# A change to a kernel

A Trainium2 kernel in raw Bass. Each change is traced through the code before it is run; then its result is given, and at the end why.

## The inputs

From the reference program:

~~~python
D_MODEL = 1024
BATCH = 1
SEQ = 256
DEPTH = 2
N_HEADS = 16
N_KV_HEADS = 4
HEAD_DIM = D_MODEL // N_HEADS
KV_GROUP = N_HEADS // N_KV_HEADS
QKV_DIM = (N_HEADS + 2 * N_KV_HEADS) * HEAD_DIM
SCALE = HEAD_DIM ** -0.5
GRID_W = 64
ROPE_THETA = 10000.0
ROPE_AXIS_DIM = HEAD_DIM // 2
Q_BLOCK = 128
WINDOW = 128
N_MIXERS = 2
N_REL_BUCKETS = 32
REL_MAX_DIST = 128
N_GROUPS = 4
EXPERTS_PER_GROUP = 4
N_EXPERTS = N_GROUPS * EXPERTS_PER_GROUP
TOP_K_IN_GROUP = 2
D_EXPERT = D_MODEL // 2
NORM_EPS = 1e-6
NEG_INF = -1e30
kernel_name = 'hybrid_axial_window_gqa_hier_moe_encoder'
_drawn_inputs = setup_inputs
def setup_inputs(seed: int = 0) -> dict:
    key = jax.random.key(seed)
    ks = jax.random.split(key, 16)
    f32 = jnp.float32
    nrm = lambda k, shape, scale: jax.random.normal(k, shape, f32) * scale
    return {
        'x': nrm(ks[0], (BATCH, SEQ, D_MODEL), 1.0),
        'ln_mix': 1.0 + nrm(ks[1], (DEPTH, D_MODEL), 0.02),
        'w_qkv': nrm(ks[2], (DEPTH, D_MODEL, QKV_DIM), D_MODEL ** -0.5),
        'q_norm': 1.0 + nrm(ks[3], (DEPTH, HEAD_DIM), 0.02),
        'k_norm': 1.0 + nrm(ks[4], (DEPTH, HEAD_DIM), 0.02),
        'w_o': nrm(ks[5], (DEPTH, N_HEADS * HEAD_DIM, D_MODEL), (N_HEADS * HEAD_DIM) ** -0.5),
        'rel_bias': nrm(ks[6], (N_HEADS, N_REL_BUCKETS), 0.5),
        'sinks': nrm(ks[7], (DEPTH // N_MIXERS, N_HEADS), 0.5),
        'ln_ffn': 1.0 + nrm(ks[8], (DEPTH, D_MODEL), 0.02),
        'w_group': nrm(ks[9], (DEPTH, D_MODEL, N_GROUPS), D_MODEL ** -0.5),
        'w_expert': nrm(ks[10], (DEPTH, D_MODEL, N_EXPERTS), D_MODEL ** -0.5),
        'w1': nrm(ks[11], (DEPTH, N_EXPERTS, D_MODEL, D_EXPERT), D_MODEL ** -0.5),
        'w3': nrm(ks[12], (DEPTH, N_EXPERTS, D_MODEL, D_EXPERT), D_MODEL ** -0.5),
        'w2': nrm(ks[13], (DEPTH, N_EXPERTS, D_EXPERT, D_MODEL), D_EXPERT ** -0.5),
    }
def setup_inputs(seed=0):
    import zlib
    import numpy as np
    out = dict(_drawn_inputs(seed))
    spreads = {}
    factors = {'ln_mix': 8.0, 'q_norm': 3.485, 'k_norm': 8.0, 'sinks': 8.0}
    for name, (base, spread) in spreads.items():
        noise = np.random.default_rng([zlib.crc32(name.encode()), seed]).standard_normal(out[name].shape)
        drawn = base * np.exp(spread * noise) if base else spread * noise
        out[name] = __import__('jax').numpy.asarray(drawn.astype(out[name].dtype))
    for name, factor in factors.items():
        out[name] = (out[name] * factor).astype(out[name].dtype)
    return out
~~~

## The kernel

This version passes the check below. Parts that the changes do not touch are left out, as marked.

~~~python
from contextlib import ExitStack
import concourse.bass as bass
import numpy as np
from concourse import mybir
F32 = mybir.dt.float32
I32 = mybir.dt.int32
ALU = mybir.AluOpType
ACT = mybir.ActivationFunctionType
AX = mybir.AxisListType.X
P = 128
D = 1024
SEQ = 256
TT = SEQ // P
KB = D // P
DEPTH = 2
HEADS, KV_HEADS, HD = 16, 4, 64
NQ, NKV = HEADS * HD, KV_HEADS * HD
SCALE = HD ** -0.5
EPS = 1e-6
NEG = -1e30
WINDOW = 128
BUCKETS = 32
GROUPS, PER_GROUP = 4, 4
EXPERTS = GROUPS * PER_GROUP
DE = 512
FB = DE // P
PAIRS = EXPERTS // 2
SLOTS = 32
ROUNDS = P // SLOTS
QUARTERS = 4
UNIT = 4096
LOGITS = GROUPS + EXPERTS
REL = 2 * SEQ
STEPS = 2 * TT
SLICES = 2 * STEPS
DUOS = 2 * SLICES
def shape_constants():
    i = np.arange(P)
    ident = np.eye(P, dtype=np.float32)
    before = (i[:, None] < i[None, :]).astype(np.float32)
# ... lines 41 to 43 left out
    half = HD // 4
# ... lines 45 to 61 left out
def encoder(nc, x, ln_mix, w_qkv, q_norm, k_norm, w_o, rel_bias, sinks, ln_ffn, w_group, w_expert,
            w1, w3, w2, table, spread, out):
    with ExitStack() as ctx:
        def sb(name, shape, dt=F32):
            return ctx.enter_context(nc.sbuf_tensor(name, shape, dt))
        def sem(name):
            return ctx.enter_context(nc.semaphore(name))
        x_sb = sb("x_sb", [P, TT, D])
# ... lines 70 to 72 left out
        TABLE = table.shape[1]
        consts = sb("consts", [P, TABLE])
        ones = sb("ones", [P, P])
        ropet = sb("ropet", [P, 2, 2, TT, HD])
        wr = sb("wr", [P, KB, LOGITS])
        gqk = sb("gqk", [P, DEPTH, 2, HD])
        gains = sb("gains", [P, 2 * DEPTH, KB])
        sink = sb("sink", [P, HEADS])
        stat = sb("stat", [P, 127])
        posm = sb("posm", [P, TT, EXPERTS])
        comb = sb("comb", [P, TT, EXPERTS])
        flag = sb("flag", [P, DEPTH], I32)
        ps = ctx.enter_context(nc.psum_tensor("ps", [P, 8, 512], F32))
        bias_dram = nc.dram_tensor("bias_rows", (HEADS, REL), F32, kind="Internal").ap()
        o = 0
        ident, o = consts[:, o:o + P], o + P
        flip, o = consts[:, o:o + P], o + P
        before, o = consts[:, o:o + P], o + P
# ... lines 91 to 94 left out
        def w13_view(unit):
            return unit.rearrange("p (e k f) -> p e k f", e=2, k=KB // 2)
        def w2_view(unit):
            return unit.rearrange("p (e k f) -> p e k f", e=2, k=FB // 2)
        def ring_w13(which, kh):
            return w13_view(ring[:, 2 * which + kh, :])
        def ring_w2(kh):
            return w2_view(ring[:, 4 + kh, :])
        wqkv = [attw[:, u, :].rearrange("p (k f) -> p k f", k=KB) for u in range(3)]
        wo = attw[:, 3:5, :].rearrange("p u f -> p (u f)").rearrange("p (b f) -> p b f", b=KB)
        def odd_w13(which, kh):
            return w13_view(attw[:, 2 * which + kh, :])
        def odd_w2(kh):
            return ring_w2(1) if kh else w2_view(attw[:, 4, :])
# ... lines 109 to 125 left out
        xg = work[:, 0:2048].rearrange("p (k c) -> p k c", k=KB)
        y_sb = work[:, 2048:3072]
        h_sb = work[:, 3072:3584]
        hT = work[:, 3584:4096].rearrange("p (k s) -> p k s", k=FB)
        ropet_flat = ropet.rearrange("p w c t d -> p (w c t d)")
        pg = ropet_flat[:, 0:256].rearrange("p (t e s) -> p t e s", t=TT, e=PER_GROUP)
        pc = ropet_flat[:, 256:384].rearrange("p (t e s) -> p t e s", t=TT, e=2)
        pcT = ropet_flat[:, 384:512]
        rt = [work[:, 2048 + 64 * n:2112 + 64 * n] for n in range(14)]
        top_at = work[:, 3840:3840 + 8 * 2 * TT].bitcast(mybir.dt.uint32)
        ssq, ms, root, rstd, log = stat[:, 0:2], stat[:, 2:4], stat[:, 4:6], stat[:, 6:8], stat[:, 103:105]
        near = stat[:, 105:107]
        ms_r2 = stat[:, 8:10]
# ... lines 139 to 165 left out
        logits_done, exp_in, exp_out, sel_ready = sem("logits_done"), sem("exp_in"), sem("exp_out"), sem("sel_ready")
        pos_done, routed, flag_ready = sem("pos_done"), sem("routed"), sem("flag_ready")
        tile_summed = sem("tile_summed")
        seeded, x_scaled = sem("seeded"), sem("x_scaled")
        moe_out_dve, moe_out_act = sem("moe_out_dve"), sem("moe_out_act")
        dve_step, act_step = sem("dve_step"), sem("act_step")
        class MoeSems:
            def __init__(self, tag, credit):
                self.pg_built = sem(tag + "pg_built")
                self.pc_built = sem(tag + "pc_built")
                self.gathered = sem(tag + "gathered")
                self.xg_copied = sem(tag + "xg_copied")
                self.pc_turned = sem(tag + "pc_turned")
                self.pct_copied = sem(tag + "pct_copied")
                self.w13_used = sem(tag + "w13_used")
                self.silu_done = sem(tag + "silu_done")
                self.h_ready = sem(tag + "h_ready")
                self.ht_done = sem(tag + "ht_done")
                self.ht_copied = sem(tag + "ht_copied")
                self.w2_used = sem(tag + "w2_used")
                self.y0_copied = sem(tag + "y0_copied")
                self.y1_copied = sem(tag + "y1_copied")
                self.scattered = sem(tag + "scattered")
                self.credit = credit
        main = MoeSems("m_", 0)
        extra = [MoeSems(f"x{L}_", 1) for L in range(DEPTH)]
        extra_landed = [sem(f"extra_landed{L}") for L in range(DEPTH)]
        SMALL = 16 * 5
        first_banks = (6, 7, 5, 4)
        w1v = w1.rearrange("l (q e) (h k p) f -> l q h e p k f", e=2, h=2, p=P)
        w3v = w3.rearrange("l (q e) (h k p) f -> l q h e p k f", e=2, h=2, p=P)
        w2v = w2.rearrange("l (q e) (h k p) f -> l q h e p k f", e=2, h=2, p=P)
        def duo_place(u):
            step, b = divmod(u, 4)
            a, tt = divmod(step, 2)
            return tt, 8 * a + 4 * (b % 2) + 2 * (b // 2)
        def more_rounds(eng, L):
            eng.wait_ge(flag_ready, L + 1)
            return eng.value_load(flag[0:1, L:L + 1], min_val=0, max_val=1)
        block = ctx.enter_context(nc.Block())
        @block.sync
        def _(sp):
            def load_wqkv(L, u):
                c = (NQ, 0, 512)[u]
                src = w_qkv[L].rearrange("(k p) f -> p k f", p=P)[:, :, c:c + 512]
                if u == 0:
                    for kh in range(2):
                        sp.dma_start(wqkv[u][:, 4 * kh:4 * kh + 4, :], src[:, 4 * kh:4 * kh + 4, :]).then_inc(wkv_landed[kh], 16)
                else:
                    sp.dma_start(wqkv[u], src).then_inc(wq_landed[u - 1], 16)
            def load_wo(L, a):
                wov = w_o[L].rearrange("(a c j d) f -> c d a j f", a=2, c=2, j=4)
                for c in range(2):
                    sp.dma_start(wo[HD * c:HD * c + HD, 4 * a:4 * a + 4, :], wov[c, :, a]).then_inc(wo_landed, 16)
            def load_unit(L, pair, u, landed, dst=None):
                view = (w1v, w3v, w2v)[u // 2]
                if dst is None:
                    dst = ring_w2(u % 2) if u >= 4 else ring_w13(u // 2, u % 2)
                for e in range(2):
                    sp.dma_start(dst[:, e], view[L, pair, u % 2, e]).then_inc(landed, 16)
            def load_even(L, pair, us):
                for u in us:
                    load_unit(L, pair, u, even_landed[u])
            def load_odd(L, pair, us):
                for u in us:
                    load_unit(L, pair, u, odd_landed[u], odd_w2(0) if u == 4 else odd_w13(u // 2, u % 2))
            def load_over(L, i):
                n = PAIRS * L + i
                load_pair = load_odd if i % 2 else load_even
                def load_last():
                    sp.wait_ge(main.w2_used, 3 * n + 3)
                    load_unit(L, i + 1, 5, last_landed)
                for u in range(4):
# ... lines 239 to 243 left out
                if i + 2 < PAIRS:
                    sp.wait_ge(main.w2_used, 3 * n + 1)
                    load_pair(L, i + 2, (4,))
                if i < 2:
                    load_last()
            xv = x.rearrange("b (t p) d -> p (b t) d", p=P)
            sp.dma_start(x_sb[:, 0, :], xv[:, 0, :]).then_inc(x_landed[0], 16)
            sp.dma_start(gain_rows[0:DEPTH * KB, :], ln_mix.rearrange("l (k p) -> (l k) p", p=P)).then_inc(turn_landed, 16)
            sp.dma_start(rel_rows, rel_bias).then_inc(turn_landed, 16)
            sp.dma_start(x_sb[:, 1, :], xv[:, 1, :]).then_inc(x_landed[1], 16)
            load_wqkv(0, 0)
            load_wqkv(0, 1)
# ... lines 256 to 262 left out
            for L in range(DEPTH):
# ... lines 264 to 275 left out
                if L + 1 < DEPTH:
# ... lines 277 to 282 left out
                    sp.wait_ge(main.w13_used, 4 * n)
                    sp.wait_ge(main.w2_used, 3 * n - 2)
                    for a in range(2):
                        load_wo(L + 1, a)
                with sp.If(more_rounds(sp, L) > 0):
                    with sp.Fori(0, ROUNDS - 1) as r:
                        with sp.Fori(0, PAIRS) as i:
                            sp.wait_ge(extra[L].w2_used, r * (3 * PAIRS) + 3 * i + 1)
                            for u in range(6):
                                load_unit(L, i, u, extra_landed[L])
# ... lines 293 to 297 left out
            for tt in range(TT):
                if tt == 0:
                    sp.wait_ge(moe_out_dve, 2 * DEPTH)
                else:
                    sp.wait_ge(moe_out_act, 2 * DEPTH)
                sp.dma_start(out.rearrange("b (t p) d -> p (b t) d", p=P)[:, tt, :],
                             x_sb[:, tt, :]).then_inc(out_written, 16)
            sp.wait_ge(out_written, 16 * TT)
        @block.gpsimd
        def _(pool):
            def load_router(L):
                pool.dma_start(wr[:, :, 0:GROUPS], w_group[L].rearrange("(k p) g -> p k g", p=P)).then_inc(wr_landed, 16)
                pool.dma_start(wr[:, :, GROUPS:LOGITS], w_expert[L].rearrange("(k p) g -> p k g", p=P)).then_inc(wr_landed, 16)
            for L in range(DEPTH):
                for w, g in enumerate((q_norm, k_norm)):
                    pool.dma_start(gqk[:, L, w, :], g[L:L + 1, :].broadcast_to([P, HD])).then_inc(small_landed, 16)
            pool.dma_start(sink[:, :], sinks.broadcast_to([P, HEADS])).then_inc(small_landed, 16)
            load_router(0)
            def scale_probs(L, u):
                pool.wait_ge(rc_ready, DUOS * L + u + 1)
                for h in range(2):
                    last = pool.tensor_scalar(prob[:, u % 4, h, :], prob[:, u % 4, h, :], rc[:, u % 4, h:h + 1], None, ALU.mult)
                last.then_inc(p_ready, 1)
            def load_bias(u):
                b = u % 4
                tt, h = duo_place(u)
                if u >= 4:
                    pool.wait_ge(max_ready, DUOS + u - 3)
                start = h * REL + P - P * tt
                tile = bass.AP(tensor=bias_dram.tensor, offset=start, ap=[[1, P], [REL, 2], [1, SEQ]])
                pool.dma_start(bias_sb[b], tile).then_inc(bias_landed[b], 16)
            for u in range(DUOS):
                scale_probs(0, u)
            pool.wait_ge(logits_done, 1)
            load_router(1)
            pool.wait_ge(bias_written, 16)
            pool.wait_ge(qkv_done, 6 * (DEPTH - 1) + 1)
            for u in range(4):
                load_bias(u)
# ... lines 337 to 341 left out
        def _(act):
            act.dma_start(consts[:, :], table).then_inc(table_landed, 16)
            act.dma_start(gain_rows[DEPTH * KB:2 * DEPTH * KB, :],
                          ln_ffn.rearrange("l (k p) -> (l k) p", p=P)).then_inc(turn_landed, 16)
            act.dma_start(spread_sb, spread).then_inc(spread_landed, 16)
            def square_x(n):
# ... lines 348 to 361 left out
                act.wait_ge(ms_log, n + 1)
                act.activation(root, log, ACT.Exp, scale=-0.5).then_inc(root_ready, 1)
            for L in range(DEPTH):
                act.preload_act_table_set("natural_log_exp_and_others")
                square_x(2 * L)
                if L == 0:
                    act.wait_ge(bias_made, 1)
                    act.copy(bias_rows, ps[0:HEADS, 3, 0:REL]).then_inc(bias_copied, 1)
                def square_heads(g):
                    w = KV_HEADS * HD if g < 2 else 512
                    act.wait_ge(qkv_done, 6 * L + g + 1)
                    if 6 * L + g:
                        act.wait_ge(hms_ready, 6 * L + g)
                    act.activation(sq[:, 0:w], ps[:, g, 0:w], ACT.Square).then_inc(sq_done, 1)
                def inverse_head_rms(g):
                    nh = KV_HEADS if g < 2 else 8
                    act.wait_ge(hms_ready, 6 * L + g + 1)
                    act.activation(hl[:, 0:nh], hm[:, 0:nh], ACT.Ln).then_inc(hms_log, 1)
                    act.wait_ge(hms_log, 6 * L + g + 1)
                    act.activation(hr[:, 0:nh], hl[:, 0:nh], ACT.Exp, scale=-0.5).then_inc(hroot_ready, 1)
                def copy_k():
                    act.wait_ge(turned, 5 * L + 1)
                    act.copy(kT.rearrange("p a t -> p (a t)"), ps[:, 6, :]).then_inc(turn_copied, 1)
                def copy_q(n):
                    a, tt = divmod(n, 2)
                    act.wait_ge(turned, 5 * L + 2 + n)
                    act.copy(qT[:, a, tt].rearrange("p j q -> p (j q)"),
                             ps[:, (7, 6, 4, 5)[n], :]).then_inc(turn_copied, 1)
# ... lines 390 to 402 left out
                def copy_probs(u):
                    v, c = divmod(u, 2)
                    act.wait_ge(pt_done, DUOS * L + u + 1)
                    if v >= 2:
                        act.wait_ge(pv_done, SLICES * L + v - 1)
                    act.copy(pT[v % 2][:, c],
                             ps[:, 6, :].rearrange("p (t q) -> p t q", t=TT)).then_inc(pt_copied, 1)
# ... lines 410 to 436 left out
                copy_probs(DUOS - 2)
                copy_probs(DUOS - 1)
                square_x(2 * L + 1)
                act.wait_ge(rstd_ready, 2 * L + 2)
                for tt in range(TT):
                    act.wait_ge(seeded, TT * L + tt + 1)
                    act.activation(x_sb[:, tt, :], x_sb[:, tt, :], ACT.Copy, scale=rstd[:, tt:tt + 1]).then_inc(x_scaled, 1)
                for n in range(2):
                    act.wait_ge(exp_in, 2 * L + n + 1)
                    if n == 0:
                        act.activation(rt[8][:, 0:TT * GROUPS], rt[8][:, 0:TT * GROUPS], ACT.Exp).then_inc(exp_out, 1)
                    else:
                        act.activation(rt[9][:, 0:TT], rt[9][:, 0:TT], ACT.Exp).then_inc(exp_out, 1)
                def moe_pair(m, R, i):
                    n = PAIRS * R + i
                    act.wait_ge(m.w13_used, 4 * n + 2)
                    act.activation(h_sb, ps[:, 6, :], ACT.Silu).then_inc(m.silu_done, 1)
                    act.wait_ge(m.ht_done, n + 1)
                    act.copy(hT.rearrange("p k s -> p (k s)"), ps[:, 6, :]).then_inc(m.ht_copied, 1)
                    act.wait_ge(m.pc_turned, n + 1)
                    act.copy(pcT, ps[:, 5, 0:P]).then_inc(m.pct_copied, 1)
                    act.wait_ge(m.w2_used, 3 * n + 3 + m.credit)
                    for tt in range(TT):
                        for e in range(2):
                            to, of = SLOTS * (2 * tt + e), SLOTS * (2 * e + tt)
                            last = act.copy(y_sb[to:to + SLOTS, 512:1024], ps[of:of + SLOTS, 5, :])
                    last.then_inc(m.y1_copied, 1)
                with act.Fori(0, PAIRS) as i:
                    moe_pair(main, L, i)
                with act.If(more_rounds(act, L) > 0):
                    with act.Fori(0, ROUNDS - 1) as r:
                        with act.Fori(0, PAIRS) as i:
                            moe_pair(extra[L], r, i)
                    act.wait_ge(extra[L].scattered, (ROUNDS - 1) * PAIRS)
                act.wait_ge(main.scattered, PAIRS * (L + 1))
                for half in range(2):
                    act.copy(x_sb[:, 1, 512 * half:512 * half + 512], ps[:, 2 + half, :]).then_inc(moe_out_act, 1)
        @block.vector
        def _(dve):
            steps = [0]
            def step(ins):
                steps[0] += 1
                ins.then_inc(dve_step, 1)
                dve.wait_ge(dve_step, steps[0])
            dve.memset(ones[:, :], 1.0)
            dve.memset(rel_t[BUCKETS:BUCKETS + 1, :], NEG).then_inc(consts_set, 1)
            dve.wait_ge(gains_turned, 1)
            dve.tensor_copy(gains.rearrange("p n k -> p (n k)"), ps[:, 0, 0:2 * DEPTH * KB]).then_inc(gains_ready, 1)
            dve.tensor_copy(rel_t[0:BUCKETS, :], ps[0:BUCKETS, 0, 64:64 + HEADS]).then_inc(gains_ready, 1)
            dve.wait_ge(gains_ready, 2)
            def make_rotary_tables():
                dve.wait_ge(small_landed, SMALL)
                dve.wait_ge(table_landed, 16)
                for w in range(2):
                    g = gqk[:, 0, w, :].rearrange("p (a f s) -> p a f s", a=2, f=2)
                    for tt in range(TT):
                        for f in range(2):
                            dve.tensor_tensor(ropet[:, w, 0, tt, :].rearrange("p (a f s) -> p a f s", a=2, f=2)[:, :, f, :],
                                              g[:, :, f, :], rope_raw[:, 0, tt], ALU.mult)
                            ins = dve.scalar_tensor_tensor(
                                ropet[:, w, 1, tt, :].rearrange("p (a f s) -> p a f s", a=2, f=2)[:, :, f, :],
                                g[:, :, 1 - f, :], -1.0 if f == 0 else 1.0, rope_raw[:, 1, tt], ALU.mult, ALU.mult)
                ins.then_inc(rope_ready, 1)
                step(dve.tensor_tensor(gqk[:, 1, 1, :], gqk[:, 1, 1, :], gqk[:, 1, 0, :], ALU.mult))
            def mean_square(n):
                dve.wait_ge(squared, TT * (n + 1))
                dve.tensor_scalar(ms, ssq, 1.0 / D, EPS, ALU.mult, ALU.add).then_inc(ms_ready, 1)
            def inverse_rms(n):
                dve.wait_ge(root_ready, n + 1)
                step(dve.scalar_tensor_tensor(near, root, -0.5, root, ALU.mult, ALU.mult))
                step(dve.tensor_tensor(near, near, ms, ALU.mult))
                dve.scalar_tensor_tensor(rstd, near, 1.5, root, ALU.add, ALU.mult).then_inc(rstd_ready, 1)
                dve.wait_ge(rstd_ready, n + 1)
            def copy_xt(n, only=None):
                for tt in range(TT) if only is None else [only]:
                    for kh in range(2):
                        dve.wait_ge(xt_done, 4 * n + 2 * tt + kh + 1)
                        g = gains[:, n // 2 + DEPTH * (n % 2), 4 * kh:4 * kh + 4].unsqueeze(2).broadcast_to([P, 4, P])
                        dve.tensor_tensor(xT[:, 4 * kh:4 * kh + 4, P * tt:P * tt + P],
                                          ps[:, 4 + 2 * tt + kh, :].rearrange("p (k q) -> p k q", k=4), g,
                                          ALU.mult).then_inc(xt_copied, 1)
            def head_norm(L, g, only=None):
# ... lines 519 to 531 left out
                def mean_squares():
                    dve.wait_ge(sq_done, 6 * L + g + 1)
                    step(dve.tensor_reduce(hs[:, 0:nh], sq[:, 0:w].rearrange("p (h d) -> p h d", h=nh), AX, ALU.add))
                    dve.tensor_scalar(hm[:, 0:nh], hs[:, 0:nh], ms_r2[:, tt:tt + 1], EPS, ALU.mult, ALU.add).then_inc(hms_ready, 1)
                def rotate(src):
                    which = 0 if part else 1
                    C, S = ropet[:, which, 0, tt, :], ropet[:, which, 1, tt, :]
                    dve.tensor_tensor(heads(t1), heads(src), C.unsqueeze(1).broadcast_to([P, nh, HD]), ALU.mult)
                    split = lambda ap: ap[:, 0:w].rearrange("p (h a f s) -> p h a f s", h=nh, a=2, f=2)
                    Sf = S.rearrange("p (a f s) -> p a f s", a=2, f=2)
                    for f in range(2):
                        for a in range(2):
                            ins = dve.tensor_tensor(split(t2)[:, :, a, f, :], split(src)[:, :, a, 1 - f, :],
                                                    Sf[:, a, f, :].unsqueeze(1).broadcast_to([P, nh, HD // 4]), ALU.mult)
                    step(ins)
                def add_rotated():
                    if part and slot >= 2:
                        dve.wait_ge(turned, 5 * L + slot)
                    dve.tensor_tensor(dst, shaped(t1), shaped(t2), ALU.add).then_inc(qkn_ready, 1)
                def inverse_norms():
                    dve.wait_ge(hroot_ready, 6 * L + g + 1)
                    step(dve.scalar_tensor_tensor(hn[:, 0:nh], hr[:, 0:nh], -0.5, hr[:, 0:nh], ALU.mult, ALU.mult))
                    step(dve.tensor_tensor(hn[:, 0:nh], hn[:, 0:nh], hm[:, 0:nh], ALU.mult))
                    step(dve.scalar_tensor_tensor(hn[:, 0:nh], hn[:, 0:nh], 1.5, hr[:, 0:nh], ALU.add, ALU.mult))
                    if part and L == 0:
                        step(dve.tensor_scalar(q_scale[:, tt, 8 * part - 8:8 * part], hn, rstd[:, tt:tt + 1], SCALE, ALU.mult, ALU.mult))
                    else:
                        step(dve.tensor_scalar(hs[:, 0:nh], hn[:, 0:nh], rstd[:, tt:tt + 1], None, ALU.mult))
                def scale_heads():
                    if slot >= 2:
                        dve.wait_ge(turned, 5 * L + slot)
                    for c in range(2):
                        ins = dve.tensor_tensor(dst[:, c], by_j(raw)[:, c],
                                                hs[:, 4 * c:4 * c + 4].unsqueeze(2).broadcast_to([P, 4, HD]), ALU.mult)
                    ins.then_inc(qkn_ready, 1)
# ... lines 567 to 606 left out
            def invert_sum(L, u):
                dve.wait_ge(exp_done, DUOS * L + u + 1)
                total = sm[:, u % 2, :]
                if L == 1:
                    step(dve.tensor_tensor(rs[:, u % 2, :], total, se[:, u % 2, :], ALU.add))
                    total = rs[:, u % 2, :]
                if u >= 4:
                    dve.wait_ge(p_ready, DUOS * L + u - 3)
                dve.reciprocal(rc[:, u % 4, :], total).then_inc(rc_ready, 1)
            def copy_o(L, s):
                a, tt = divmod(s, 2)
                dve.wait_ge(pv_done, SLICES * L + 2 * s + 2)
                if s == 0:
                    dve.wait_ge(qkv_done, 6 * (L + 1))
                dve.tensor_copy(oT[:, 4 * a:4 * a + 4, P * tt:P * tt + P],
                                ps[:, 7, :].rearrange("p (j q) -> p j q", j=4)).then_inc(o_copied, 1)
            E = EXPERTS
# ... lines 624 to 630 left out
            def choose(L):
# ... lines 632 to 651 left out
                for tt in range(TT):
                    ins = dve.scalar_tensor_tensor(sel[:, tt, :], slot_no[:, 0:E], at_e[:, tt, 1:2], oh1[:, tt, :],
                                                   ALU.is_equal, ALU.add)
                ins.then_inc(sel_ready, 1)
                dve.wait_ge(sel_ready, L + 1)
            def weigh_choice_in(L):
                dve.tensor_tensor(eg, lg8[:, :, 0:GROUPS], top_g[:, :, 0:1].broadcast_to([P, TT, GROUPS]), ALU.subtract)
                dve.tensor_tensor(e12.unsqueeze(2), top_e[:, :, 1:2], top_e[:, :, 0:1], ALU.subtract)
                step(dve.tensor_tensor(oh2, sel, oh1, ALU.subtract))
                step(dve.tensor_tensor(eg, eg, rstd.unsqueeze(2).broadcast_to([P, TT, GROUPS]), ALU.mult))
                dve.tensor_tensor(e12, e12, rstd, ALU.mult).then_inc(exp_in, 2)
                dve.wait_ge(exp_in, 2 * L + 2)
            def place(L):
                dve.wait_ge(pos_done, L + 1)
                step(dve.scalar_tensor_tensor(posm[:, :, 0:E], ps[:, 4, 64:64 + TT * E].rearrange("p (t w) -> p t w", t=TT),
                                              1.0, sel, ALU.add, ALU.mult))
                build_gather(main, 0)
                step(dve.tensor_reduce(sum_g[:, 0:1], ps[:, 4, 64 + TT * E:64 + 2 * TT * E], AX, ALU.max))
                dve.tensor_scalar(flag[:, L:L + 1], sum_g[:, 0:1], float(SLOTS), None, ALU.is_gt).then_inc(flag_ready, 1)
                dve.wait_ge(flag_ready, L + 1)
            def weigh_choice(L):
                dve.wait_ge(exp_out, 2 * L + 2)
                dve.tensor_scalar(second_w, e12, 1.0, None, ALU.add)
                step(dve.tensor_reduce(sum_g, eg, AX, ALU.add))
                step(dve.tensor_tensor(sum_g, sum_g, second_w, ALU.mult))
                step(dve.reciprocal(first_w, sum_g))
                step(dve.tensor_tensor(second_w, first_w, e12, ALU.mult))
                dve.tensor_tensor(oh1, oh1, first_w.unsqueeze(2).broadcast_to([P, TT, E]), ALU.mult)
                step(dve.tensor_tensor(oh2, oh2, second_w.unsqueeze(2).broadcast_to([P, TT, E]), ALU.mult))
                step(dve.tensor_tensor(comb[:, :, :], oh1[:, :, :], oh2[:, :, :], ALU.add))
            def experts(t, n, count):
                return t[:, :, n:n + count] if isinstance(n, int) else t[:, :, bass.ds(n, count)]
            def spread_over(t, n, count):
                return experts(t, n, count).unsqueeze(3).broadcast_to([P, TT, count, SLOTS])
            def build_gather(m, group):
                places = place_no.unsqueeze(1).unsqueeze(1).broadcast_to([P, TT, PER_GROUP, SLOTS])
                dve.tensor_tensor(pg, places, spread_over(posm, PER_GROUP * group, PER_GROUP),
                                  ALU.is_equal).then_inc(m.pg_built, 1)
            def build_combine(m, pair, j):
                dve.tensor_tensor(pc, pg[:, :, 2 * j:2 * j + 2, :], spread_over(comb, 2 * pair, 2),
                                  ALU.mult).then_inc(m.pc_built, 1)
            def copy_gathered(L, m, G, q, bank):
                dve.wait_ge(m.gathered, QUARTERS * G + q + 1)
                g = gains[:, L + DEPTH, 2 * q:2 * q + 2].unsqueeze(2).broadcast_to([P, 2, 2 * P])
                dve.tensor_tensor(xg[:, 2 * q:2 * q + 2, :], ps[:, bank, :].rearrange("p (k c) -> p k c", k=2), g,
                                  ALU.mult).then_inc(m.xg_copied, 1)
            def moe_pair(L, m, R, i, group, j, first=False, last=False):
                n = PAIRS * R + i
                G = GROUPS * R + group
                if not first:
                    dve.wait_ge(m.pc_turned, n)
                dve.wait_ge(m.pg_built, (GROUPS + m.credit) * R + group + m.credit + 1)
                build_combine(m, i, j)
                if j and not last:
                    dve.wait_ge(m.pc_built, n + 1)
                    build_gather(m, group + 1)
                dve.wait_ge(m.silu_done, n + 1)
                dve.wait_ge(m.w13_used, 4 * n + 4)
                dve.tensor_tensor(h_sb, h_sb, ps[:, 7, :], ALU.mult).then_inc(m.h_ready, 1)
                if j and not last:
                    copy_gathered(L, m, G + 1, 0, 7)
                    copy_gathered(L, m, G + 1, 1, 6)
                    copy_gathered(L, m, G + 1, 2, 7)
                dve.wait_ge(m.w2_used, 3 * n + 2 + m.credit)
                for tt in range(TT):
                    for e in range(2):
                        to, of = SLOTS * (2 * tt + e), SLOTS * (2 * e + tt)
                        ins = dve.tensor_copy(y_sb[to:to + SLOTS, 0:512], ps[of:of + SLOTS, 4, :])
                ins.then_inc(m.y0_copied, 1)
                if j and not last:
                    copy_gathered(L, m, G + 1, 3, 7)
            def first_group(L, m, R):
                for q, bank in enumerate(first_banks):
                    copy_gathered(L, m, GROUPS * R, q, bank)
            def moe_round(L, m, R, first):
                moe_pair(L, m, R, 0, 0, 0, first=first)
                with dve.Fori(0, GROUPS - 1) as g:
                    moe_pair(L, m, R, 2 * g + 1, g, 1)
                    moe_pair(L, m, R, 2 * g + 2, g + 1, 0)
                moe_pair(L, m, R, PAIRS - 1, GROUPS - 1, 1, last=True)
            for L in range(DEPTH):
# ... lines 733 to 770 left out
                with dve.If(more_rounds(dve, L) > 0):
                    m = extra[L]
                    dve.wait_ge(main.scattered, PAIRS * (L + 1))
                    with dve.Fori(0, ROUNDS - 1) as r:
                        dve.tensor_scalar(posm[:, :, :], posm[:, :, :], -float(SLOTS), None, ALU.add).then_inc(m.pg_built, 1)
                        dve.wait_ge(m.pg_built, (GROUPS + 1) * r + 1)
                        build_gather(m, 0)
                        first_group(L, m, r)
                        moe_round(L, m, r, True)
                        dve.wait_ge(m.scattered, PAIRS * r + PAIRS)
                dve.wait_ge(tile_summed, L + 1)
                for half in range(2):
                    dve.tensor_copy(x_sb[:, 0, 512 * half:512 * half + 512], ps[:, half, :]).then_inc(moe_out_dve, 1)
        @block.tensor
        def _(pe):
# ... lines 786 to 806 left out
            for L in range(DEPTH):
# ... lines 808 to 829 left out
                def turn_k():
                    pe.wait_ge(qkn_ready, 6 * L + 2)
                    pe.wait_ge(xt_copied, 8 * L + 4)
                    for a in range(2):
                        for t in range(TT):
                            last = pe.transpose(ps[:, 6, 256 * a + P * t:256 * a + P * t + P],
                                                kn[:, t, P * a:P * a + P], ident)
                    last.then_inc(turned, 1)
                def turn_q(n):
                    pe.wait_ge(qkn_ready, 6 * L + 3 + n)
                    if n == 1:
                        pe.wait_ge(turn_copied, 5 * L + 1)
                    for j in range(4):
                        last = pe.transpose(ps[:, (7, 6, 4, 5)[n], P * j:P * j + P], qn[:, n % 2, P * j:P * j + P], order)
                    last.then_inc(turned, 1)
# ... lines 845 to 861 left out
                def turn_probs(u):
                    pe.wait_ge(p_ready, DUOS * L + u + 1)
                    if u:
                        pe.wait_ge(pt_copied, DUOS * L + u)
                    else:
                        pe.wait_ge(turn_copied, 5 * L + 3)
                    for t in range(TT):
                        for h in range(2):
                            q0 = 256 * t + P * h
                            last = pe.transpose(ps[:, 6, q0:q0 + P], prob[:, u % 4, h, P * t:P * t + P], order)
                    last.then_inc(pt_done, 1)
# ... lines 873 to 951 left out
                def seed(tt):
                    for half in range(2):
                        last = pe.matmul(ps[:, 2 * tt + half, :], ident, x_sb[:, tt, 512 * half:512 * half + 512], start=True, stop=True)
                    last.then_inc(seeded, 1)
# ... lines 956 to 966 left out
                E = EXPERTS
                sel_row = sel.rearrange("p t w -> p (t w)")
                pe.matmul(ps[:, 4, 64:64 + 2 * E], before, sel_row, start=True, stop=True)
                pe.matmul(ps[:, 4, 64 + 2 * E:64 + 4 * E], ones[:, :], sel_row, start=True, stop=True).then_inc(pos_done, 1)
                def gather(m, q, bank):
                    room = ps[:, bank, :].rearrange("p (k e t s) -> p k e t s", k=2, e=PER_GROUP, t=TT)
                    for k in range(2):
                        c = (2 * q + k) * P
                        for tt in range(TT):
                            last = pe.matmul(room[:, k, :, tt, :], x_sb[:, tt, c:c + P],
                                             pg[:, tt].rearrange("p e s -> p (e s)"), start=True, stop=True)
                    last.then_inc(m.gathered, 1)
                def scatter(m, n, final=False):
                    pe.wait_ge(m.y0_copied, n)
                    pe.wait_ge(m.y1_copied, n)
                    for half in range(2):
                        for tt in range(TT):
                            rows = slice(2 * SLOTS * tt, 2 * SLOTS * tt + 2 * SLOTS)
                            last = pe.matmul(ps[:, 2 * tt + half, :], pcT[rows, :], y_sb[rows, 512 * half:512 * half + 512],
                                             start=False, stop=False, skip_group_check=True, tile_position=(2 * SLOTS * tt, 0))
                            if final and half and tt == 0:
                                last.then_inc(tile_summed, 1)
                    last.then_inc(m.scattered, 1)
                def moe_pair(m, R, i, group, j, built, landed, w13=ring_w13, w2=ring_w2, first=False, last_pair=False):
                    n = PAIRS * R + i
                    G = GROUPS * R + group
                    fetch = j and not last_pair
                    for which in range(2):
                        for k in range(KB):
                            if k % 4 == 0:
                                landed(2 * which + k // 4)
                            if not j and not which and k in (0, 6):
                                pe.wait_ge(m.xg_copied, QUARTERS * G + (4 if k else 3))
                            for e in range(2):
                                c = 2 * SLOTS * (2 * j + e)
                                last = pe.matmul(ps[64 * e:64 * e + 64, 6 + which, :],
                                                 xg[:, k, c:c + 2 * SLOTS], w13(which, k // 4)[:, e, k % 4, :],
                                                 start=(k == 0), stop=(k == KB - 1), tile_position=(0, 64 * e))
                            if k % 4 == 3:
                                last.then_inc(m.w13_used, 1)
                    if not first:
                        scatter(m, n)
                    pe.wait_ge(m.h_ready, n + 1)
                    for k in range(FB):
                        last = pe.transpose(ps[:, 6, P * k:P * k + P], h_sb[:, P * k:P * k + P], ident)
                    last.then_inc(m.ht_done, 1)
                    if fetch:
                        pe.wait_ge(m.pg_built, built + 1)
                        gather(m, 0, 7)
                    pe.wait_ge(m.pc_built, n + 1)
                    for tt in range(TT):
                        last = pe.matmul(ps[64 * tt:64 * tt + 64, 5, 0:P], pc[:, tt].rearrange("p e s -> p (e s)"), ident,
                                         start=True, stop=True, tile_position=(0, 64 * tt))
                    last.then_inc(m.pc_turned, 1)
                    pe.wait_ge(m.ht_copied, n + 1)
                    def down(kh, half):
                        for k in range(2 * kh, 2 * kh + 2):
                            for e in range(2):
                                last = pe.matmul(ps[64 * e:64 * e + 64, 4 + half, :],
                                                 hT[:, k, 64 * e:64 * e + 64],
                                                 w2(kh)[:, e, k % 2, 512 * half:512 * half + 512],
                                                 start=(k == 0), stop=(k == FB - 1), tile_position=(0, 64 * e))
                        return last
                    landed(4)
                    down(0, 0)
                    pe.wait_ge(m.pct_copied, n + 1)
                    down(0, 1).then_inc(m.w2_used, 1)
                    if fetch:
                        gather(m, 1, 6)
                        pe.wait_ge(m.xg_copied, QUARTERS * G + QUARTERS + 1)
                        gather(m, 2, 7)
                    landed(5)
                    for half in range(2):
                        down(1, half).then_inc(m.w2_used, 1)
                    if fetch:
                        pe.wait_ge(m.xg_copied, QUARTERS * G + QUARTERS + 3)
                        gather(m, 3, 7)
                def first_group(m, L):
                    for q, bank in enumerate(first_banks):
                        if q == QUARTERS - 1:
                            pe.wait_ge(flag_ready, L + 1)
                        gather(m, q, bank)
                def moe_round(m, R, built, even_has, odd_has, odd_w13, odd_w2):
                    moe_pair(m, R, 0, 0, 0, built, even_has(0, 0), first=True)
                    with pe.Fori(0, GROUPS - 1) as g:
                        moe_pair(m, R, 2 * g + 1, g, 1, g + built, odd_has(2 * g + 1, g), odd_w13, odd_w2)
                        moe_pair(m, R, 2 * g + 2, g + 1, 0, g + built + 1, even_has(2 * g + 2, g + 1))
                    moe_pair(m, R, PAIRS - 1, GROUPS - 1, 1, built + GROUPS - 1, odd_has(PAIRS - 1, GROUPS - 1), odd_w13, odd_w2,
                             last_pair=True)
                pe.wait_ge(main.pg_built, GROUPS * L + 1)
                pe.wait_ge(x_scaled, TT * (L + 1))
                first_group(main, L)
                b0 = PAIRS * L
                def even_has(i, half_i):
                    return lambda u: pe.wait_ge(*((even_landed[u], 32 * half_i + 32 * (PAIRS // 2 * L + 1)) if u < 5 else
                                                  (last_landed, 32 * i + 32 * (b0 + 1))))
                def odd_has(i, half_i):
                    return lambda u: pe.wait_ge(*((odd_landed[u], 32 * half_i + 32 * (PAIRS // 2 * L + 1)) if u < 5 else
                                                  (last_landed, 32 * i + 32 * (b0 + 1))))
# ... lines 1066 to 1070 left out
            def rounds_of(L):
                m = extra[L]
                pe.transpose(ps[:, 7, 0:P], ident, ident).then_inc(m.w2_used, 1)
                with pe.Fori(0, ROUNDS - 1) as r:
                    has = lambda i, half_i: (lambda u: pe.wait_ge(extra_landed[L], 192 * PAIRS * r + 192 * i + 192))
                    built = (GROUPS + 1) * r + 2
                    pe.wait_ge(m.pg_built, built)
                    first_group(m, L)
                    moe_round(m, r, built, has, has, ring_w13, ring_w2)
                    scatter(m, PAIRS * r + PAIRS)
# ... lines 1081 to 1086 left out
_INS = ["x", "ln_mix", "w_qkv", "q_norm", "k_norm", "w_o", "rel_bias", "sinks", "ln_ffn", "w_group", "w_expert",
        "w1", "w3", "w2"]
def kernel(**inputs):
# ... lines 1090 to 1094 left out
    for name, a in [(n, np.ascontiguousarray(inputs[n])) for n in _INS] + [("table", table), ("spread", spread)]:
        arrays[f"in_{name}_dram"] = a
        args.append(nc.dram_tensor(f"in_{name}_dram", a.shape, mybir.dt.from_np(a.dtype), kind="ExternalInput").ap())
    out = nc.dram_tensor("out_dram", (1, SEQ, D), F32, kind="ExternalOutput").ap()
# ... lines 1099 to 1102 left out
~~~

## The check

Each version is built for the chip and then run in the instruction-level simulator with its race detector on. The run must end, and the outputs must be finite and agree with the reference within bounds. A version can fail by a data race, a semaphore race, a deadlock, NaN or inf, wrong values, a read of memory that it has not written, or a refusal by the build. The simulator fills memory that was never written with NaN and refuses most reads of bytes that still belong to an earlier tile.

## Change 1, to the kernel above

~~~diff
--- before.py
+++ after.py
@@ -77,6 +77,7 @@
         wr = sb("wr", [P, KB, LOGITS])
         gqk = sb("gqk", [P, DEPTH, 2, HD])
         gains = sb("gains", [P, 2 * DEPTH, KB])
+        next_gains = sb("next_gains", [P, DEPTH, KB])
         sink = sb("sink", [P, HEADS])
         stat = sb("stat", [P, 127])
         posm = sb("posm", [P, TT, EXPERTS])
@@ -129,7 +130,7 @@
         hT = work[:, 3584:4096].rearrange("p (k s) -> p k s", k=FB)
         ropet_flat = ropet.rearrange("p w c t d -> p (w c t d)")
         pg = ropet_flat[:, 0:256].rearrange("p (t e s) -> p t e s", t=TT, e=PER_GROUP)
-        pc = ropet_flat[:, 256:384].rearrange("p (t e s) -> p t e s", t=TT, e=2)
+        pc = ropet_flat[:, 256:384]
         pcT = ropet_flat[:, 384:512]
         rt = [work[:, 2048 + 64 * n:2112 + 64 * n] for n in range(14)]
         top_at = work[:, 3840:3840 + 8 * 2 * TT].bitcast(mybir.dt.uint32)
@@ -169,6 +170,7 @@
         seeded, x_scaled = sem("seeded"), sem("x_scaled")
         moe_out_dve, moe_out_act = sem("moe_out_dve"), sem("moe_out_act")
         dve_step, act_step = sem("dve_step"), sem("act_step")
+        next_gains_landed = sem("next_gains_landed")
         class MoeSems:
             def __init__(self, tag, credit):
                 self.pg_built = sem(tag + "pg_built")
@@ -192,9 +194,9 @@
         extra_landed = [sem(f"extra_landed{L}") for L in range(DEPTH)]
         SMALL = 16 * 5
         first_banks = (6, 7, 5, 4)
-        w1v = w1.rearrange("l (q e) (h k p) f -> l q h e p k f", e=2, h=2, p=P)
-        w3v = w3.rearrange("l (q e) (h k p) f -> l q h e p k f", e=2, h=2, p=P)
-        w2v = w2.rearrange("l (q e) (h k p) f -> l q h e p k f", e=2, h=2, p=P)
+        w1v = w1.rearrange("l (q e) (p h k) f -> l q h e p k f", e=2, h=2, p=P)
+        w3v = w3.rearrange("l (q e) (p h k) f -> l q h e p k f", e=2, h=2, p=P)
+        w2v = w2.rearrange("l (q e) (p h k) f -> l q h e p k f", e=2, h=2, p=P)
         def duo_place(u):
             step, b = divmod(u, 4)
             a, tt = divmod(step, 2)
@@ -313,6 +315,7 @@
                     pool.dma_start(gqk[:, L, w, :], g[L:L + 1, :].broadcast_to([P, HD])).then_inc(small_landed, 16)
             pool.dma_start(sink[:, :], sinks.broadcast_to([P, HEADS])).then_inc(small_landed, 16)
             load_router(0)
+            pool.dma_start(next_gains[:, :, :], ln_ffn.rearrange("l (p k) -> p l k", p=P)).then_inc(next_gains_landed, 16)
             def scale_probs(L, u):
                 pool.wait_ge(rc_ready, DUOS * L + u + 1)
                 for h in range(2):
@@ -440,7 +443,9 @@
                 act.wait_ge(rstd_ready, 2 * L + 2)
                 for tt in range(TT):
                     act.wait_ge(seeded, TT * L + tt + 1)
-                    act.activation(x_sb[:, tt, :], x_sb[:, tt, :], ACT.Copy, scale=rstd[:, tt:tt + 1]).then_inc(x_scaled, 1)
+                    seeds = ps[:, 2 * tt:2 * tt + 2, :].rearrange("p h f -> p (h f)").rearrange("p (q k) -> p k q", k=KB)
+                    act.activation(x_sb[:, tt, :].rearrange("p (k q) -> p k q", k=KB), seeds, ACT.Copy,
+                                   scale=rstd[:, tt:tt + 1]).then_inc(x_scaled, 1)
                 for n in range(2):
                     act.wait_ge(exp_in, 2 * L + n + 1)
                     if n == 0:
@@ -450,17 +455,14 @@
                 def moe_pair(m, R, i):
                     n = PAIRS * R + i
                     act.wait_ge(m.w13_used, 4 * n + 2)
-                    act.activation(h_sb, ps[:, 6, :], ACT.Silu).then_inc(m.silu_done, 1)
+                    act.activation(h_sb.rearrange("p (k q) -> p k q", k=FB), ps[:, 6, :].rearrange("p (q k) -> p k q", k=FB),
+                                   ACT.Silu).then_inc(m.silu_done, 1)
                     act.wait_ge(m.ht_done, n + 1)
                     act.copy(hT.rearrange("p k s -> p (k s)"), ps[:, 6, :]).then_inc(m.ht_copied, 1)
                     act.wait_ge(m.pc_turned, n + 1)
                     act.copy(pcT, ps[:, 5, 0:P]).then_inc(m.pct_copied, 1)
                     act.wait_ge(m.w2_used, 3 * n + 3 + m.credit)
-                    for tt in range(TT):
-                        for e in range(2):
-                            to, of = SLOTS * (2 * tt + e), SLOTS * (2 * e + tt)
-                            last = act.copy(y_sb[to:to + SLOTS, 512:1024], ps[of:of + SLOTS, 5, :])
-                    last.then_inc(m.y1_copied, 1)
+                    act.copy(y_sb[:, 512:1024], ps[:, 5, :]).then_inc(m.y1_copied, 1)
                 with act.Fori(0, PAIRS) as i:
                     moe_pair(main, L, i)
                 with act.If(more_rounds(act, L) > 0):
@@ -688,11 +690,11 @@
                 dve.tensor_tensor(pg, places, spread_over(posm, PER_GROUP * group, PER_GROUP),
                                   ALU.is_equal).then_inc(m.pg_built, 1)
             def build_combine(m, pair, j):
-                dve.tensor_tensor(pc, pg[:, :, 2 * j:2 * j + 2, :], spread_over(comb, 2 * pair, 2),
-                                  ALU.mult).then_inc(m.pc_built, 1)
+                dve.tensor_tensor(pc.rearrange("p (e t s) -> p t e s", t=TT, e=2), pg[:, :, 2 * j:2 * j + 2, :],
+                                  spread_over(comb, 2 * pair, 2), ALU.mult).then_inc(m.pc_built, 1)
             def copy_gathered(L, m, G, q, bank):
                 dve.wait_ge(m.gathered, QUARTERS * G + q + 1)
-                g = gains[:, L + DEPTH, 2 * q:2 * q + 2].unsqueeze(2).broadcast_to([P, 2, 2 * P])
+                g = next_gains[:, L, 2 * q:2 * q + 2].unsqueeze(2).broadcast_to([P, 2, 2 * P])
                 dve.tensor_tensor(xg[:, 2 * q:2 * q + 2, :], ps[:, bank, :].rearrange("p (k c) -> p k c", k=2), g,
                                   ALU.mult).then_inc(m.xg_copied, 1)
             def moe_pair(L, m, R, i, group, j, first=False, last=False):
@@ -707,20 +709,18 @@
                     build_gather(m, group + 1)
                 dve.wait_ge(m.silu_done, n + 1)
                 dve.wait_ge(m.w13_used, 4 * n + 4)
-                dve.tensor_tensor(h_sb, h_sb, ps[:, 7, :], ALU.mult).then_inc(m.h_ready, 1)
+                h = h_sb.rearrange("p (k q) -> p k q", k=FB)
+                dve.tensor_tensor(h, h, ps[:, 7, :].rearrange("p (q k) -> p k q", k=FB), ALU.mult).then_inc(m.h_ready, 1)
                 if j and not last:
                     copy_gathered(L, m, G + 1, 0, 7)
                     copy_gathered(L, m, G + 1, 1, 6)
                     copy_gathered(L, m, G + 1, 2, 7)
                 dve.wait_ge(m.w2_used, 3 * n + 2 + m.credit)
-                for tt in range(TT):
-                    for e in range(2):
-                        to, of = SLOTS * (2 * tt + e), SLOTS * (2 * e + tt)
-                        ins = dve.tensor_copy(y_sb[to:to + SLOTS, 0:512], ps[of:of + SLOTS, 4, :])
-                ins.then_inc(m.y0_copied, 1)
+                dve.tensor_copy(y_sb[:, 0:512], ps[:, 4, :]).then_inc(m.y0_copied, 1)
                 if j and not last:
                     copy_gathered(L, m, G + 1, 3, 7)
             def first_group(L, m, R):
+                dve.wait_ge(next_gains_landed, 16)
                 for q, bank in enumerate(first_banks):
                     copy_gathered(L, m, GROUPS * R, q, bank)
             def moe_round(L, m, R, first):
@@ -979,13 +979,16 @@
                 def scatter(m, n, final=False):
                     pe.wait_ge(m.y0_copied, n)
                     pe.wait_ge(m.y1_copied, n)
-                    for half in range(2):
-                        for tt in range(TT):
-                            rows = slice(2 * SLOTS * tt, 2 * SLOTS * tt + 2 * SLOTS)
-                            last = pe.matmul(ps[:, 2 * tt + half, :], pcT[rows, :], y_sb[rows, 512 * half:512 * half + 512],
-                                             start=False, stop=False, skip_group_check=True, tile_position=(2 * SLOTS * tt, 0))
-                            if final and half and tt == 0:
-                                last.then_inc(tile_summed, 1)
+                    for turn in range(2):
+                        for e in range(2):
+                            half = (e + turn) % 2
+                            for tt in range(TT):
+                                row = SLOTS * (2 * e + tt)
+                                last = pe.matmul(ps[:, 2 * tt + half, :], pcT[row:row + SLOTS, :],
+                                                 y_sb[row:row + SLOTS, 512 * half:512 * half + 512],
+                                                 start=False, stop=False, skip_group_check=True, tile_position=(row, 0))
+                                if final and turn and e and tt == 0:
+                                    last.then_inc(tile_summed, 1)
                     last.then_inc(m.scattered, 1)
                 def moe_pair(m, R, i, group, j, built, landed, w13=ring_w13, w2=ring_w2, first=False, last_pair=False):
                     n = PAIRS * R + i
@@ -1014,10 +1017,7 @@
                         pe.wait_ge(m.pg_built, built + 1)
                         gather(m, 0, 7)
                     pe.wait_ge(m.pc_built, n + 1)
-                    for tt in range(TT):
-                        last = pe.matmul(ps[64 * tt:64 * tt + 64, 5, 0:P], pc[:, tt].rearrange("p e s -> p (e s)"), ident,
-                                         start=True, stop=True, tile_position=(0, 64 * tt))
-                    last.then_inc(m.pc_turned, 1)
+                    pe.transpose(ps[:, 5, 0:P], pc, ident).then_inc(m.pc_turned, 1)
                     pe.wait_ge(m.ht_copied, n + 1)
                     def down(kh, half):
                         for k in range(2 * kh, 2 * kh + 2):
~~~

### Trace

1. The diff, hunk by hunk.
- `next_gains` is a new SBUF buffer of 2*8*4 = 64 bytes per partition.
- `pc` becomes a flat [128,128] view of the same bytes.
- `next_gains_landed` is a new semaphore.
- `w1v`, `w3v`, `w2v` change from `(h k p)` to `(p h k)`.
- A pool DMA loads `next_gains`.
- The ACT scaling reads `ps` banks 2tt and 2tt+1, and writes `x_sb` in permuted order.
- Silu and the h product permute `h_sb` while reading banks 6 and 7.
- The y copies become one whole copy each, from banks 4 and 5.
- `build_combine` writes `pc` in (e t s) order.
- `copy_gathered` takes `next_gains`, and `first_group` gains a wait.
- `scatter` uses four 32-row tiles.
- `pc` is turned by one transpose into bank 5.

2. Weights w1 and w3. With 1024 = 128*2*4, partition p, half h, block k holds row 8p+4h+k. Block kk = 4h+k therefore carries d = 8p+kk: p=0, kk=0 is row 0; p=5, kk=6 is row 46; p=127, kk=7 is row 1023. `view[L, pair, u % 2, e]` is still [p,k,f] with k=4, the shape of `dst[:, e]`. The landed counts stay at two DMAs of 16 per unit.

3. Does `xg` follow that order? `seeds` splits 1024 columns as (q k) with k=8, so view element (k,q) is column 8q+k. It is stored at `x_sb` column 128k+q. `gather` takes `c = (2 * q + k) * P` as the stationary block, so output partition p of block kk is d = 8p+kk. Last case: kk=7, p=127 gives 1023. The gain source `ln_ffn.rearrange("l (p k) -> p l k", p=P)` gives `next_gains[p,L,kk]` = ln_ffn[L,8p+kk]. All three orders agree.

4. Is the PSUM source valid and ordered? `seed(tt)` writes both halves of tile tt through `ident` with `start=True`; the second matmul increments `seeded`, and ACT waits `TT * L + tt + 1`. The Trainium skill's TensorE page says MATMULs complete in program order, so the first half is covered. While ACT reads banks 0 and 1, `seed(1)` writes 2 and 3. The position matmuls use bank 4. Scatters into banks 0 to 3 come behind `pe.wait_ge(x_scaled, TT * (L + 1))`. The `x_sb` overwrite still follows the seed's read of it. A read across two banks in one instruction is legal by the advanced-details page. Lines 956 to 966 are left out and are not guessed at.

5. Does anything need `x_sb` in natural order afterwards? The gathers of all rounds want the permuted order. At the layer's end both `x_sb` tiles are rewritten from banks 0 to 3, whose columns are natural. The printed router transpose path `copy_xt` keeps `gains`, and `wr` keeps `(k p)`. That closes.

6. w2 and h. Partition p, block kk holds w2 row 4p+kk. Silu puts `ps` column 4q+k at `h_sb` column 128k+q. The product reads bank 7 through the same view and reads `h_sb` as (k q), so each element meets its own partner. Transposing block k puts f = 4q+k on partition q, which matches `w2(kh)[:, e, k % 2]` with k = 2kh + k%2. The product has one PSUM and one SBUF input, and is legal.

7. Slot rows. In `gather`, `room` columns run e, t, s. For expert e, `c = 2 * SLOTS * (2 * j + e)` takes 64 columns ordered t, s. `down` writes them at partitions 64e+32t+s. The two whole copies keep that row in `y_sb`. `pc` is now 64e+32t+s by `(e t s)`, and the transpose gives `pcT` the same row. `scatter` uses row = 32*(2e+tt): (0,0) is 0, (0,1) is 32, (1,0) is 64, (1,1) is 96. Each goes to banks 2tt and 2tt+1, so values are right.

8. Bank 5 ordering. The transpose follows `scatter(m, n)`, which waits `y1_copied`, so the last y copy has left bank 5. In a first pair the gathered content of bank 5 is covered by the `xg_copied` wait for 4. `down(0, 1)` still waits `pct_copied`. The transpose still waits `pc_built` n+1, and the next `build_combine` waits `pc_turned`.

9. Scatter order, by hand (row, bank):
- turn 0: (0,0), (32,2), (64,1), (96,3)
- turn 1: (0,1), (32,3), (64,0), (96,2)

Each of the four banks gets each half once per expert, so eight partial sums land correctly. No `start=True` touches banks 0 to 3 after the seed. `tile_summed` sits on the seventh matmul, (64,0). Bank 1 had its last write at the fifth and bank 0 at the seventh, so tile 0 is complete. The eighth writes bank 2 only, away from DVE's read of banks 0 and 1.

10. Do different row tiles collide in one bank? Before, each bank had one row tile; now bank 1 is written by the third matmul (row 64) and the fifth (row 0). The PSUM page warns that simultaneous writes from different row tiles raise an error. The fifth shares its row tile with the first and queues behind it, by which time the third, started two issue steps later, is near its end. Four consecutive matmuls always hit four different banks. Program-order start and completion fix the sum's order, but no printed wait excludes a few nanoseconds of overlap at the tail. This stays an open risk, not a certain failure.

11. The new DMA. `next_gains` is written whole, [128,2,8] from a matching source, and has its own semaphore, raised once to 16. `dve.wait_ge(next_gains_landed, 16)` stands in `first_group` ahead of the first `copy_gathered` of a round; pool issues the DMA without a preceding wait on DVE. Repeating the wait in loops is harmless, since 16 stays reached. The main round's call lies in left-out lines 733 to 770.

12. Space. Lines 70 to 72 are left out, so the total cannot be formed; the views imply a nearly full SBUF (x_sb 8192, six ring and five attw units of 16384, work at least 16384: 204800 of about 212992 bytes before the small buffers). Listed small buffers add 5188, `consts` at least 1536, leaving at most 1468 before the rest of `consts`, and 64 more is small.

13. Weighing. Permutations, slot rows, counts and bank order all close. The riskiest new access is the fifth scatter matmul into bank 1 after row tile 64; the interleave by `half = (e + turn) % 2` spaces it and queue order sequences it, though not by a semaphore. A bank conflict is the leading alternative, then space. The forecast is a pass.

Verdict before the run: it passes the check (chance of passing: 69 in 100).

### Result

The version failed with a data race.

~~~text
PsumBankConflict: PSUM bank conflict (core 0): PE WRITE(ps) and the earlier PE WRITE(ps) both use PSUM bank 1, partitions 0-31, and nothing orders them: the earlier instruction is PE instruction #389 and engine PE is only synchronized with PE instructions through #354. PSUM collision: two Tensor Engine matmuls from different row tiles (stationary operands at SBUF partitions 64 and 0, tiling mode 32x128) write the same PSUM bank quadrant (partitions 0-127 and 0-127) without ordering. The PE array runs different row tiles of one tiling mode concurrently; on trn2 this is NRT error 1004 (PSUM_COLLISION) at 4 or more fp32 columns per matmul and silently wrong sums at 1-2 columns.
Prior Instruction I-3155 :  PE Matmult out=[dt.float32@ps_set+512:[[4096, 128], [1, 512]]] in=[dt.float32@work_set+264704:[[4096, 32], [1, 512]], dt.float32@ropet_set+33152:[[512, 32], [1, 128]]] start_tensor_calc=False stop_tensor_calc=False tile_size=(32, 128) tile_position=(64, 0) 
Current Instruction I-3157 :  PE Matmult out=[dt.float32@ps_set+512:[[4096, 128], [1, 512]]] in=[dt.float32@work_set+2560:[[4096, 32], [1, 512]], dt.float32@ropet_set+384:[[512, 32], [1, 128]]] start_tensor_calc=False stop_tensor_calc=False tile_size=(32, 128) tile_position=(0, 0) 
~~~

## Trying a fix

Step 10 left this risk open. PE #389 is the third `scatter` matmul, row tile 64 into bank 1; the current PE write is the fifth, row tile 0 into bank 1. Nothing orders them. A completion wait between the turns covers all four banks and keeps the 32-row tiles.

~~~diff
--- before.py
+++ after.py
@@ -189,4 +189,5 @@
                 self.y1_copied = sem(tag + "y1_copied")
                 self.scattered = sem(tag + "scattered")
+                self.turn_done = sem(tag + "turn_done")
                 self.credit = credit
         main = MoeSems("m_", 0)
@@ -981,4 +982,7 @@
                     pe.wait_ge(m.y1_copied, n)
                     for turn in range(2):
+                        if turn:
+                            last.then_inc(m.turn_done, 1)
+                            pe.wait_ge(m.turn_done, n)
                         for e in range(2):
                             half = (e + turn) % 2
~~~

The fourth matmul's increment comes after the first three complete in program order, so every turn-1 write is ordered behind the other row tile's write. One increment falls per `scatter` call, and `n` numbers the calls of its `MoeSems`, so the count matches. Between two scatters the `y0_copied` wait already covers the older turn. Three more semaphores are needed; the left-out final call and later faults that this one hid are the remaining risk. Chance of passing: 86 in 100.

The patched version passed the check.

The run confirms that one completion wait between the turns satisfies the race detector with the 32-row tiles kept; it was not run on a chip. The patch cures the fault. It gives up the overlap of the fourth matmul with the fifth. The forecast's match of `n` to every main call rests partly on the left-out final `scatter`. No other printed place needed mending.

## Why change 1 failed

The rule is in the Trainium skill's PSUM page: different row tiles must not write one bank at the same time, and software must order them. Before the change, the 64-row slices gave banks 0 and 1 only row tile 0, and banks 2 and 3 only row tile 64. The page reports a measured hardware error for writes this wide, so a chip would likely be harmed, though this kernel was not run on one.

The trace in hindsight. Step 10 met the right pair and left it as an open risk. It says "Four consecutive matmuls always hit four different banks", but the list in step 9 reads banks 0, 2, 1, 3, 1, 3, 0, 2, so the second to fifth hit 2, 1, 3, 1. Step 9 also says each bank "gets each half once per expert". A bank holds one half of one tile and gets one matmul per expert, from two different row tiles, so "land correctly" did not follow.

That the third matmul is "near its end" when the fifth starts behind the first did not clear the pair. The TensorE page gives starts about 4 ns apart for different row tiles. The third would begin about 8 ns after the first and still be streaming when the first stops, so an overlap was to be expected. "Program-order start and completion" fixes order, not separation.

The same step noticed that formerly "each bank had one row tile". With no printed wait between the turns, that decided the case. Step 13 then leaned on the interleave, though it leaves only one matmul between the third and the fifth. The patched version makes the queue wait for completion there, which program order alone did not do.

To carry over. When matmuls use more than one row tile, list (row tile, bank, output quadrants) for each in issue order, whether or not they accumulate. If two different row tiles of one tiling mode write the same quadrant of one bank without a synchronizing wait or an explicit drain between them, treat it as a PSUM collision, since matmul program order and interleaving do not separate them.
